# A change to a kernel

A Trainium2 kernel in raw Bass. Each change is traced through the code before it is run; then its result is given, and at the end why.

## The inputs

From the reference program:

~~~python
D_MODEL = 1024
BATCH = 1
SEQ = 512
DEPTH = 2
N_MIXERS = 2
N_A_LAYERS = (DEPTH + 1) // 2
N_B_LAYERS = DEPTH // 2
DIL_CONFIGS = ((128, 1), (512, 4), (2048, 16))
N_GROUPS = len(DIL_CONFIGS)
A_HEADS = 8
A_HEAD_DIM = 128
A_WIDTH = A_HEADS * A_HEAD_DIM
A_QKV_COLS = 3 * N_GROUPS * A_WIDTH
B_HEADS = 8
Q_LORA = 256
KV_LORA = 128
NOPE_DIM = 128
ROPE_DIM = 64
V_DIM = 128
QK_DIM = NOPE_DIM + ROPE_DIM
B_IN_COLS = Q_LORA + KV_LORA + ROPE_DIM
D_FF = 4 * D_MODEL
ROPE_THETA = 10000.0
EPS = 1e-6
Q_BLOCK = 128
NEG_FILL = -1e30
POOL_WINDOWS = (2, 4, 8, 16)
N_POOL_GROUPS = 4
POOL_GROUP_DIM = D_MODEL // 16
POOL_WIDTH = N_POOL_GROUPS * POOL_GROUP_DIM
HEAD_DIM = 64
N_Q_HEADS = D_MODEL // 128
N_KV_HEADS = 2
GROUP = N_Q_HEADS // N_KV_HEADS
Q_WIDTH = N_Q_HEADS * HEAD_DIM
KV_WIDTH = N_KV_HEADS * HEAD_DIM
WINDOW = 128
ROT_DIM = HEAD_DIM // 4
ROPE_THETA_2 = 500000.0
CONV_WIDTH = D_MODEL // 4
CONV_K = 3
N_BRANCHES = 3
FFN_K = 3
ALPHA = (2 * DEPTH) ** 0.25
def setup_inputs(seed=0):
    out = dict(first_inputs(seed))
    for name, value in second_inputs(seed + 1).items():
        if name != "x":
            out[name + "_2"] = value
    return out
def setup_inputs(seed=0):
    import zlib
    import numpy as np
    out = dict(_drawn_inputs(seed))
    spreads = {}
    factors = {'a_q_gain': 6.308,
     'a_k_gain': 5.762,
     'b_q_a_gain': 8.0,
     'b_kv_a_gain': 2.864,
     'b_q_gain': 8.0,
     'b_k_gain': 8.0,
     'pool_scale_2': 2.824,
     'attn_sinks_2': 59.568}
    for name, (base, spread) in spreads.items():
        noise = np.random.default_rng([zlib.crc32(name.encode()), seed]).standard_normal(out[name].shape)
        drawn = base * np.exp(spread * noise) if base else spread * noise
        out[name] = __import__('jax').numpy.asarray(drawn.astype(out[name].dtype))
    for name, factor in factors.items():
        out[name] = (out[name] * factor).astype(out[name].dtype)
    return out
~~~

## The kernel

This version passes the check below. Parts that the changes do not touch are left out, as marked.

~~~python
from contextlib import ExitStack, contextmanager
import numpy as np
import concourse.bass as bass
from concourse import mybir
F32 = mybir.dt.float32
F32R = mybir.dt.float32r
BF16 = mybir.dt.bfloat16
I32 = mybir.dt.int32
ALU = mybir.AluOpType
ACT = mybir.ActivationFunctionType
AX_X = mybir.AxisListType.X
P = 128
S = 512
D = 1024
KT = D // P
SLAB = 1024
# ... lines 17 to 20 left out
NSQ = 4
A_HEADS, A_GROUPS = 8, 3
# ... lines 23 to 25 left out
UP_SETS = D_FF2 // P // 2
DEPTH2 = 2
ALPHA = float((2 * 2) ** 0.25)
A_SCALE = 128.0 ** -0.5
B_SCALE = 192.0 ** -0.5
H_SCALE = 64.0 ** -0.5
# ... lines 32 to 42 left out
L_POOL, L_CONV, L_LN1G, L_LN1B, L_LN2G, L_LN2B, L_SINK = 0, 2, 8, 16, 24, 32, 40
L_TAPS = 48
N_LPAR = L_TAPS + 3 * 4 * UP_SETS
L_MIX = N_LPAR
N_LALL = N_LPAR + 2 * P
A_PAIR = dict(slab=18, group=6, sq=12, qk=12)
M_STEPS, M_PER = 32, 8
def m_round_at(pair):
    return max(M_PER * (pair - 1) - 1, 0)
def m_at(j, lag):
# ... lines 53 to 63 stand in the diff
    def __add__(self, k):
        return Pos(self.n + k, self.terms)
    def inside(self, per, i):
# ... lines 67 to 69 left out
    def value(self, k=0):
        v = self.n + k
        for per, i in self.terms:
            v = i * per + v
        return v
# ... lines 75 to 83 left out
        self.at = {name: Pos(0) for name in self.NAMES}
    def take(self, name, k=1):
        at = self.at[name]
        self.at[name] = at + k
        return at
# ... lines 89 to 117 left out
def add_waits(eng, sem, pos, k=0):
    if pos.terms or pos.n + k > 0:
        eng.wait_ge(sem, pos.value(k))
def block_program(nc, n_slabs, x_in, weights, consts, tables, masks_a, swaps_a, gains, table_h, layer_in, posn, out):
    with ExitStack() as ctx:
        def sb(name, shape, dt=F32):
            return ctx.enter_context(nc.sbuf_tensor(name, shape, dt))
        def sem(name):
            return ctx.enter_context(nc.semaphore(name))
        XT = sb("XT", [P, KT, S])
        HH = sb("HH", [P, KT, S], F32R)
        HL = sb("HL", [P, KT, S], F32R)
        MH = sb("MH", [P, KT, S], F32R)
        ML = sb("ML", [P, KT, S], F32R)
# ... lines 132 to 136 left out
        lpar = sb("lpar", [P, N_LALL])
# ... lines 138 to 140 left out
        arena = sb("arena", [P, 44 * S + 256])
        arena_r = nc.alloc_sbuf_tensor_at("arena_r", [P, 44 * S + 256], F32R, offset=arena_at)
        def tiles_r(at, n):
            return arena_r[:, at * S:(at + n) * S]
        def tiles(at, n=1):
            return arena[:, at * S:(at + n) * S]
        def tiles3(at, n):
            return tiles(at, n).rearrange("p (n s) -> p n s", s=S)
# ... lines 149 to 156 left out
        sq = tiles3(7, NSQ)
# ... lines 158 to 184 left out
        vM2 = tuple(tiles(at, 2).rearrange("p (t s) -> p t s", s=256) for at in (40, 9))
        rs_k = (tiles3(13, 2), tiles3(23, 20)[:, 0:20:19, :])
        smM, pTM = tuple(tiles(18 + n) for n in range(3)), tiles3(21, 2)
        XS = tiles3(26, 8)
        XS4 = XS.rearrange("p (n k) s -> p n k s", k=2)
        SH = tiles_r(34, 6).rearrange("p (m n t) -> p m n t", m=3, n=4)
        SL = tiles_r(5, 6).rearrange("p (m n t) -> p m n t", m=3, n=4)
        x_sum = [tiles(at, 2).rearrange("p (n t) -> p n t", n=4) for at in (40, 5, 7, 9)]
# ... lines 193 to 200 stand in the diff
        mask_h = arena[:, 4 * S:4 * S + 256]
        posf = tiles(22)
# ... lines 203 to 205 left out
        wsum = arena[:, 8 * S:8 * S + 2 * UP].rearrange("p (n s) -> p n s", s=UP)
        pooled = tiles3(11, 2)
        mg = tiles3(5, 8)
        ycv = tiles3(5, 8)
        hfH = tiles3(13, NHF)
        xc, gb = tiles3(16, 2), tiles3(18, 2)
        sg = tiles3(16, 4)
# ... lines 213 to 218 stand in the diff
        kzH = tiles3(32, 2)
        vzH = tiles(34, 2).rearrange("p (h t s) -> p h t s", h=2, s=P)
        vtH = tiles(36)
        smH = tiles3(36, 3)
# ... lines 223 to 240 left out
        split_src, split_hi, split_done = sem("split_src"), sem("split_hi"), sem("split_done")
# ... lines 242 to 265 left out
        ln_var, x_final = sem("ln_var"), sem("x_final")
        ln_last, ln_sum, sq_half = sem("ln_last"), sem("ln_sum"), sem("sq_half")
        off_ready, centred = sem("off_ready"), sem("centred")
        rs_half, src_half, hi_half = sem("rs_half"), sem("src_half"), sem("hi_half")
        dve_held, pe_held = sem("dve_held"), sem("pe_held")
# ... lines 271 to 276 stand in the diff
            eng.sem_inc(sem, 1)
        def bank(g, n):
# ... lines 279 to 307 left out
        def tw_bank(g, n):
            return ps[:, 4 * g.mod(2) + n, :].rearrange("p (n t) -> p n t", t=256)
# ... lines 310 to 328 left out
        def _(sp):
# ... lines 330 to 355 left out
        def _(pool):
# ... lines 357 to 367 left out
        def _(act):
# ... lines 369 to 384 left out
            def high_parts(first, k, widths=(SLAB,)):
                for j in range(k):
                    w = widths[j % len(widths)]
                    high_part(first + j, w)
                    less_high_part(first + j, w)
            def set_of(nslab, between=None, at=0, done=0):
                g, s = c.take("group"), c.take("slab", nslab)
                if done:
                    high_parts(s + (SLOTS + done), nslab - done)
                elif between is not None:
                    high_parts(s + SLOTS, at)
                    between()
                    high_parts(s + (SLOTS + at), nslab - at)
                else:
                    high_parts(s + SLOTS, nslab)
                return g, s + (nslab - 1)
            def write_high(dst, src, s):
                act.wait_ge(split_src, s.value(1))
                act_f(dst, src, ACT.Copy).then_inc(split_hi, 1)
# ... lines 404 to 555 left out
            def a_pair(pair, before, second):
                q = c.take("qk", 12)
                if pair:
                    g0, last = a_finish(pair - 1, before)
# ... lines 560 to 562 left out
                g1, last = a_next(g0, n0, q)
                n1 = a_results(g1, 1, last, lambda: high_parts(last + SLOTS, 1))
                g2, last = a_next(g1, n1, q + 4)
                n2 = a_results(g2, 2, last, lambda: high_parts(last + SLOTS, 1))
                g, last = a_next(g2, n2, q + 8)
                wait_used(act, last)
                act_f(vA[:, :, :], ps[:, 4 * g.mod(2):4 * g.mod(2) + 4, :], ACT.Copy).then_inc(acc_free[g.mod(2)], FREE)
# ... lines 570 to 577 left out
                act_f(vB[64:P, 0:4, :], src[0:64], ACT.Copy)
                act_f(vB[0:64, 1:5, :], src[64:P], ACT.Copy).then_inc(ap_v, 1)
                high_parts(s + (SLOTS + 1), 1)
                return g
# ... lines 582 to 590 stand in the diff
                act.drain()
                act.wait_ge(split_done, sp.value(2 * i))
                act_f(hf2, tw_out, ACT.Square)
                act_f(MH[:, 2 * i:2 * i + 2, :], tw_out, ACT.Square).then_inc(split_hi, 2)
            def scaled_highs(last_up, layer):
# ... lines 596 to 598 left out
                act_f(HH[:, 1:KT:2, 256:S], XS[:, 1:KT:2, 256:S], ACT.Copy).then_inc(xs_hi, 1)
            def sum_high(n, layer):
                act.wait_ge(xs_sum, 4 * layer + n + 1)
                if n == 0:
                    dst = HH[:, 0:KT:2, 256:S]
                else:
# ... lines 605 to 611 stand in the diff
                        s = c.take("split", 4)
                        for t in range(4):
                            wait_taken(act, g, t + 1)
                            if t >= NHF:
                                act.wait_ge(split_done, (s + t).value(1 - NHF))
                            else:
                                add_waits(act, split_done, s, 0)
                            act_f(hf[:, t % NHF, :], relu[:, t % 2, :], ACT.Square)
                            act_f(MH[:, 4 * half + t, :], relu[:, t % 2, :], ACT.Square).then_inc(split_hi, 1)
# ... lines 621 to 624 left out
                    high_parts(s0 + 13, 3)
                def twist_quarter(q):
                    s, k, sp = c.take("slab", 8), k0 + 4 * (q - 1), c.take("split", 8)
# ... lines 628 to 634 stand in the diff
                        twist_square(k, i, sp)
                    high_parts(s + 12, 4)
                for q in range(4):
# ... lines 638 to 660 left out
            _, last = a_finish(A_HEADS // 2 - 1, before)
# ... lines 662 to 692 left out
            def m_gained(b, n, first, pair, gain):
                return act_f(m_in[pair % 2][:, first:first + n, :], ps[:, b:b + n, :], ACT.Identity,
                             scale=par[:, gain:gain + 1])
# ... lines 696 to 795 left out
            def closing(nslab, beta, end=False):
                g, s, gl = c.take("group"), c.take("slab", nslab) + SLOTS, c.take("group")
                n, ln = c.take("sq", KT), c.take("ln")
# ... lines 799 to 823 left out
                for k, at in enumerate(HALVES):
# ... lines 825 to 827 left out
                    act_f(rsH[:, at], rsH[:, at], ACT.Exp, scale=-0.5).then_inc(ts_ready if k else rs_half, 1)
                p = c.take("split", KT)
                if not end:
                    act.wait_ge(src_half, ln.value(1))
                    act_f(HH[:, 0, first], XT[:, 0, first], ACT.Identity, bias=lpar[:, beta:beta + 1])\
                        .then_inc(hi_half, 1)
                for t in range(KT):
                    act.wait_ge(split_src, (p + t).value(1))
                    bias = lpar[:, beta + t:beta + t + 1]
                    if t == 0 and not end:
                        act_f(HH[:, 0, second], XT[:, 0, second], ACT.Identity, bias=bias).then_inc(split_hi, 1)
                        less_high_part(s + (nslab - 2))
                        continue
                    if end:
                        act_f(XT[:, t, :], XT[:, t, :], ACT.Identity, bias=bias).then_inc(x_final, 1)
                        continue
                    act_f(HH[:, t, :], XT[:, t, :], ACT.Identity, bias=bias).then_inc(split_hi, 1)
                    if t in (1, 4, 6):
# ... lines 846 to 855 stand in the diff
                    for t in range(4):
                        tap = L_TAPS + 4 * (2 * UP_SETS + first + k) + t
                        act_f(ycv[:, yb + t, :], bank(g, t), ACT.Identity, scale=lpar[:, tap:tap + 1])\
                            .then_inc(y_ready, 1)
                    for t in range(2):
                        wait_taken(act, g, t + 1)
                        act_f(silu[:, t, :], ycv[:, yb + t, :], ACT.Silu).then_inc(silu_ready, 1)
                    for t in range(2):
                        write_high(MH[:, 2 * k + t, :], hfH[:, t, :], s + t)
# ... lines 865 to 871 stand in the diff
                g, last = set_of(4, done=2 if layer else 0)
                act.wait_ge(h_ready, hl.value(1))
                act.dma_start(lpar[:, :], layer_in[layer]).then_inc(layer_load, 16)
                wait_used(act, last)
                for dst, t in ((u[:, 0, 16:UP], 0), (u[:, 1, 16:UP], 1), (xc[:, 0, :], 2), (xc[:, 1, :], 3)):
                    act_f(dst, bank(g, t), ACT.Copy).then_inc(acc_free[g.mod(2)], 1)
                g, last = set_of(2)
                wait_used(act, last)
                act_f(qh[:, 4, :], bank(g, 0), ACT.Copy).then_inc(kq_ready, 1)
                act_f(vtH, bank(g, 1), ACT.Copy).then_inc(vt_ready, 1)
                gkv = g
                def values_out():
                    act.wait_ge(vt_turned, hl.value(1))
                    vps = bank(gkv, 2).rearrange("p (t s) -> p t s", s=P)
                    act_f(vzH[:, 0, :, 0:64], vps[:, :, 0:64], ACT.Copy).then_inc(acc_free[gkv.mod(2)], 1)
                    act_f(vzH[:, 1, :, 64:P], vps[:, :, 64:P], ACT.Copy).then_inc(acc_free[gkv.mod(2)], 2)
                g, last = set_of(4, values_out, 2)
# ... lines 889 to 891 left out
                g, last = set_of(4)
# ... lines 893 to 907 left out
                def exp_heads(j, a):
# ... lines 909 to 912 left out
                    for h in range(2):
                        op = act_f(smH[:, j % 3, h * w:(h + 1) * w], smH[:, j % 3, h * w:(h + 1) * w], ACT.Exp,
                                   scale=H_SCALE, bias=col[:, b + 16 + h:b + 17 + h],
# ... lines 916 to 975 left out
        def _(pe):
# ... lines 977 to 1002 left out
            def features(nslab, xh, xl, ready, first=0, n_tiles=4, width=512, per_slab=2, between=None, at=1, inside=None,
                         high_ready=None):
                n_k = nslab * per_slab
                def body(g, slot, k, kt):
                    if kt == 0 and high_ready is not None:
                        for n, at in enumerate(HALVES):
                            high_ready(n)
                            for t in range(n_tiles):
                                for w in (wh, wl):
                                    mm(bank(g, t)[:, at], w[:, slot, t * P:(t + 1) * P], xh[:, first, at],
                                       start=n == 0 and w is wh, stop=False, skip_group_check=True)
                        ready(0)
                        for t in range(n_tiles):
                            mm(bank(g, t), wh[:, slot, t * P:(t + 1) * P], xl[:, first, :], start=False, stop=False,
                               skip_group_check=True)
                        return None
                    ready(kt)
                    for t in range(n_tiles):
                        at = k * width + t * P
                        for w, x in ((wh, xh), (wh, xl), (wl, xh)):
                            op = mm(bank(g, t), w[:, slot, at:at + P], x[:, first + kt, :],
                                    start=(kt == 0 and w is wh and x is xh), stop=(kt == n_k - 1 and w is wl),
                                    skip_group_check=high_ready is not None)
                    return op
                return slab_set(nslab, per_slab, body, between, at, inside)
# ... lines 1028 to 1102 left out
            def a_output(g, pair, unit):
# ... lines 1104 to 1108 left out
                for _, half, layout, i, _, _ in steps:
                    for b in range(2):
# ... lines 1111 to 1115 left out
                        first, last = unit % 4 == half == b == 0, unit % 4 == 3 and half == b == 1
# ... lines 1117 to 1127 left out
            def a_pair(pair, ready, again, between, before):
# ... lines 1129 to 1133 left out
                g2 = features(4, HH, HL, nothing, inside=lambda kt: a_sums(g1, 3 * pair + 1, kt))
                tokens(4, 2, 512, lambda x, kt, t: x[:, kt, t:S:4], inside=lambda kt: a_sums(g2, 3 * pair + 2, kt))
                gs = c.take("group")
                a_scores(gs, pair, 0, q)
# ... lines 1138 to 1144 stand in the diff
                    x_hi, x_lo = right
                    w_hi_lo = left
                    for n, (w, x) in enumerate(((0, x_hi), (0, x_lo), (1, x_hi))):
                        op = mm(tw_bank(g, at // 2)[:, at % 2, :], w_hi_lo[w], x, start=opens and n == 0,
                                stop=closes and n == 2, skip_group_check=True)
                    return op
                for j in range(2):
                    slot = (s + j).mod(SLOTS)
                    wait_low(s + j)
                    for p in range(2):
                        n = 2 * j + p
                        opens, closes = n == 0, n == 3
                        def given(block):
                            at = 256 * block + P * p
                            return wh[:, slot, at:at + P], wl[:, slot, at:at + P]
                        def made(m):
                            return (t_hi[k % 2][:, m, j, P * p:P * p + P], t_lo[k % 2][:, m, j, P * p:P * p + P])
# ... lines 1162 to 1180 stand in the diff
                for q in range(4):
                    s = c.take("split", 8)
                    if q == 0:
                        features(4, HH, HL, split_ready(s1), between=norm_sum, at=2)
                        scale_read()
                        features(4, HH, HL, nothing)
                    else:
# ... lines 1188 to 1194 stand in the diff
            g = c.take("group")
            pe.wait_ge(warm_ready, 1)
            for _ in range(6):
                mm(bank(g, 3), warm[:, 0:P], warm, start=True, stop=True)
            s1, s2 = c.take("split", KT), c.take("split", KT)
# ... lines 1200 to 1222 left out
            s1 = c.take("split", KT)
# ... lines 1224 to 1235 left out
            s1 = c.take("split", 3)
# ... lines 1237 to 1359 left out
            def closing(nslab, xh, xl, end=False):
                g, s, gl = c.take("group"), c.take("slab", nslab), c.take("group")
                ln, n = c.take("ln"), c.take("sq", KT)
# ... lines 1363 to 1412 left out
            def high_of(s, ln=None):
                def wait(half):
                    if half == 0 and ln is not None:
                        pe.wait_ge(hi_half, ln.value(1))
                    else:
                        pe.wait_ge(split_hi, s.value(1))
# ... lines 1419 to 1428 stand in the diff
            for layer in turns(c, DEPTH2, H_LAYER):
                hl = c.take("hl")
                entered = c.at["split"] + (-KT)
                features(4, HH, HL, split_ready(entered),
                         high_ready=high_of(entered, c.at["ln"] + (-1) if layer else None))
                def rotate(g, first, n):
                    for t in range(n):
                        pe.wait_ge(kq_ready, hl.times(5).value(first + t + 1))
                        mm(bank(g, t), rot_w, qh[:, (first + t + 4) % 5, :], start=True, stop=True).then_inc(rot_done, 1)
                def turn_values(g):
                    pe.wait_ge(vt_ready, hl.value(1))
# ... lines 1440 to 1485 left out
                def transpose(j):
                    if j > 0:
                        pe.wait_ge(att_c, (a + j).value(0))
                    pe.wait_ge(att_n, (a + j).value(1))
                    for b in range(blocks(j)):
                        op = nc.tensor.transpose(h_turned(gate, b * P, P), smH3[j % 3][:, b * P:(b + 1) * P], ident)
                    op.then_inc(att_t, 1)
# ... lines 1493 to 1505 left out
                done = gate_tiles(8, GATE_LEAD - 8)
                for i in range(H_STEPS + 3):
                    if i < H_STEPS:
                        score(i)
                    done = gate_tiles(done, gate_tiles_at(i))
# ... lines 1511 to 1529 left out
        def _(dve):
# ... lines 1531 to 1621 left out
            def residual(nslab, half, scale=None):
                g, s = c.take("group"), c.take("slab", nslab)
                dve.drain()
                wait_used(dve, s + (nslab - 1))
                for t in range(4):
                    x = XT[:, 4 * half + t, :]
                    if scale is None:
                        op = v.tensor_tensor(x, bank(g, t), x, ALU.add)
                    else:
                        op = v.scalar_tensor_tensor(out=x, in0=x, scalar=scale, in1=bank(g, t), op0=ALU.mult, op1=ALU.add)
                    op.then_inc(acc_free[g.mod(2)], 1)
# ... lines 1633 to 1743 left out
            def twist_raw(k, s):
                n = s.mod(SLOTS)
                for m in range(2):
                    dve.wait_ge(w_load[n + m], s.div(SLOTS).times(16).value(16))
                dve.drain()
                b12, b11, b21, b22 = (raw[:, n:n + 2, 256 * m:256 * m + 256] for m in range(4))
                v.tensor_tensor(t_raw[:, 0], b12, b11, ALU.subtract)
                v.tensor_tensor(t_raw[:, 1], b22, b12, ALU.subtract)
                dve.drain()
                v.tensor_tensor(t_raw[:, 2], b22, t_raw[:, 0], ALU.subtract)
                dve.drain()
                v.tensor_tensor(t_raw[:, 3], b21, t_raw[:, 2], ALU.subtract).then_inc(tw_raw, 1)
# ... lines 1756 to 1773 stand in the diff
                at = slice(2 * i, 2 * i + 2)
                v.tensor_tensor(ML[:, at, :], hf2, MH[:, at, :], ALU.subtract).then_inc(split_done, 2)
# ... lines 1776 to 1781 left out
            def input_sums(layer):
                x11, x21 = XS4[:, :, 0, 0:256], XS4[:, :, 0, 256:S]
                x12, x22 = XS4[:, :, 1, 0:256], XS4[:, :, 1, 256:S]
                s1, s2, s3, s4 = x_sum
                v.tensor_tensor(s1, x21, x22, ALU.add).then_inc(xs_sum, 1)
                dve.drain()
                v.tensor_tensor(s2, s1, x11, ALU.subtract).then_inc(xs_sum, 1)
                v.tensor_tensor(s3, x11, x21, ALU.subtract).then_inc(xs_sum, 1)
                dve.drain()
                v.tensor_tensor(s4, x12, s2, ALU.subtract).then_inc(xs_sum, 1)
# ... lines 1792 to 1797 left out
                v.tensor_tensor(HL[:, 0:KT:2, 256:S], s1, HH[:, 0:KT:2, 256:S], ALU.subtract).then_inc(xs_done, 1)
                for m, raw_sum in enumerate((s2, s3, s4)):
# ... lines 1800 to 1812 stand in the diff
                        if i == 1:
                            twist_low(k + 3)
                        twist_hidden(i, sp)
                def first_quarter():
                    for half in range(2):
                        g, last = skip_set(4)
# ... lines 1819 to 1822 left out
                        dve.sem_inc(split_src, 4)
                        wait_used(dve, last)
                        for t in range(5):
                            if t < 4:
                                if t >= 2:
                                    dve.wait_ge(split_hi, (s + t).value(-1))
# ... lines 1829 to 1872 left out
            g, last = skip_set(4)
# ... lines 1874 to 2011 left out
            def copy_low(s, first):
                for t in range(4):
                    dve.wait_ge(split_hi, (s + t).value(first + 1))
                    v.tensor_tensor(HL[:, first + t, :], XT[:, first + t, :], HH[:, first + t, :], ALU.subtract)\
                        .then_inc(split_done, 1)
            stream = c.at["split"] + 32
            ffn(lambda: copy_low(stream, 0), 1)
            c.take("split", KT)
            copy_low(stream, 4)
# ... lines 2021 to 2030 stand in the diff
                ln, ts, n = c.take("ln"), c.take("ts"), c.take("sq", KT)
                x = [XT[:, t, :] for t in range(KT)]
# ... lines 2033 to 2039 left out
                dve.wait_ge(ln_mean, ln.value(1))
                for t in range(4):
                    v.tensor_tensor(x[t], x[t], bank(gl, 0), ALU.subtract).then_inc(ln_x, 1)
# ... lines 2043 to 2101 left out
                dve.wait_ge(rs_half, ln.value(1))
                scaled(0, first).then_inc(src_half, 1)
                dve.wait_ge(ts_ready, ts.value(1))
                scaled(0, second).then_inc(split_src, 1)
                for t in range(KT):
                    if t + 1 < KT:
                        if end and t + 1 >= 4:
                            dve.wait_ge(centred, t + 1 - 3)
                        scaled(t + 1).then_inc(split_src, 1)
# ... lines 2111 to 2115 left out
                        low(t)
                    dve.drain()
                if end:
# ... lines 2119 to 2130 stand in the diff
                    yb = 4 * (k % 2)
                    def tap(w, t):
                        at = L_TAPS + 4 * (w * UP_SETS + first + k) + t
                        return lpar[:, at:at + 1]
                    for w in (1, 0):
                        for t in range(4):
                            if w:
                                dve.wait_ge(y_ready, n.times(4).value(t + 1))
                            y = ycv[:, yb + t, 2 - w:S]
                            op = v.scalar_tensor_tensor(out=y, in0=bank(g, t)[:, 0:S - 2 + w], scalar=tap(w, t), in1=y,
                                                        op0=ALU.mult, op1=ALU.add)
                            if not w:
                                op.then_inc(acc_free[g.mod(2)], 1)
                        dve.drain()
                    def make(t, tile):
# ... lines 2146 to 2151 stand in the diff
            for layer in turns(c, DEPTH2, H_LAYER):
                hl = c.take("hl")
                g0, _ = skip_set(4)
                gkv, _ = skip_set(2)
                gq, _ = skip_set(4)
                g1, _ = skip_set(4)
                gate, _ = skip_set(4)
                c.take("group")
# ... lines 2160 to 2165 stand in the diff
                    src, n_levels = u[:, t, :], 2 + 2 * t
                    for level in range(n_levels):
                        w = 1 << level
                        rows = slice(64, P) if level == n_levels - 1 else slice(0, P)
# ... lines 2170 to 2178 left out
                for n, t in enumerate((4, 0, 1, 2, 3)):
                    g = gq if t < 4 else gkv
                    dve.wait_ge(rot_done, hl.times(5).value(n + 1))
# ... lines 2182 to 2196 left out
                for w in (2, 1, 0):
                    for t in range(2):
                        tap = lpar[:, L_CONV + 2 * w + t:L_CONV + 2 * w + t + 1]
# ... lines 2200 to 2242 left out
                def low_part(j):
                    dve.wait_ge(att_h, (a + j).value(1))
                    h, lo = out_at(j)
                    v.tensor_tensor(lo, out_raw[:, (j % 4) * P:(j % 4 + 1) * P], h, ALU.subtract).then_inc(low_done, 1)
# ... lines 2247 to 2261 left out
                for half in range(2):
                    for b, k in enumerate((1, 2, 1)):
                        if half or b:
                            gg, _ = skip_set(4)
                        g, last = skip_set(k)
# ... lines 2267 to 2278 left out
                        for t in range(5):
# ... lines 2280 to 2282 left out
                            if t >= 1:
                                m = mg[:, half * 4 + t - 1, :]
                                op = v.tensor_tensor(m, m, sqH[:, t - 1, :], ALU.add)
                                if b == 2:
                                    op.then_inc(split_src, 1)
# ... lines 2288 to 2294 left out
                for first, sets in H_PARTS:
                    up_part(first, sets)
                closing(sets, None, L_LN2G, L_LN2B, layer == DEPTH2 - 1)
# ... lines 2298 to 2306 stand in the diff
    k, n = w.shape
    kt, per = k // P, SLAB // width
    w = w.reshape(kt // per if kt >= per else 1, min(kt, per), P, n // width, width)
    w = w.transpose(3, 0, 2, 1, 4).reshape(-1, P, min(kt, per) * width)
    out = np.zeros((w.shape[0], P, SLAB), w.dtype)
    out[:, :, :w.shape[2]] = w
    return out
def weight_stream(a):
    out = []
    w = a["a_w_qkv"][0].reshape(D, 3, A_GROUPS, A_HEADS, P)
    for pair in range(A_HEADS // 2):
# ... lines 2318 to 2333 left out
    for pair in range(B_HEADS // 2):
# ... lines 2335 to 2340 left out
    for layer in range(DEPTH2):
# ... lines 2342 to 2352 left out
        for half in range(2):
            at = slice(512 * half, 512 * half + 512)
            for b in range(3):
                out.append(slabs(gates[:, b, at], 512))
                out.append(slabs(branches[b][:, at], 512))
        out.append(slabs(a["w_o_2"][layer], 512))
# ... lines 2359 to 2365 stand in the diff
    f = np.float32
    c = np.zeros((P, N_CONST), f)
# ... lines 2368 to 2418 left out
    for layer in range(2):
# ... lines 2420 to 2432 left out
    for layer in range(DEPTH2):
# ... lines 2434 to 2439 left out
        for at, name in ((L_LN1G, "ln1_g_2"), (L_LN1B, "ln1_b_2"), (L_LN2G, "ln2_g_2"), (L_LN2B, "ln2_b_2")):
# ... lines 2441 to 2473 left out
~~~

## The check

Each version is built for the chip and then run in the instruction-level simulator with its race detector on. The run must end, and the outputs must be finite and agree with the reference within bounds. A version can fail by a data race, a semaphore race, a deadlock, NaN or inf, wrong values, a read of memory that it has not written, or a refusal by the build. The simulator fills memory that was never written with NaN and refuses most reads of bytes that still belong to an earlier tile. The race detector takes semaphore waits and drains, with what follows from them, as order. Queue order serves between TensorE's matmuls and transposes, except in the row-tile case below; on another engine it does not order a compute instruction's write after an earlier compute instruction's read, whatever the distance. It also counts as data races, when nothing orders them, two engines on one PSUM bank and 32-partition quadrant, reads included; two matmuls from different row tiles of one tiling mode into one bank and quadrant; and two Pool instructions in which different Q7 cores both read or both write the same 16 partitions, the cores being counted from each operand's start partition. A wait on an engine's compute instruction covers its earlier compute instructions. Most reads of SBUF or PSUM bytes last written under another tensor's name are refused, padding included.

## Change 1, to the kernel above

~~~diff
--- before.py
+++ after.py
@@ -53,11 +53,14 @@
     for pair in range(1, M_STEPS // M_PER):
         if j == m_round_at(pair) + lag:
             return pair
-H_PARTS = ((0, 3), (3, 4), (7, 4))
+H_PARTS = ((0, 3), (3, 2), (5, 2), (7, 4))
+H_TWIST = ((3, 2), (5, 2))
 H_STEPS = 16
 HALVES = (slice(0, 256), slice(256, 512))
 GATE_LEAD = 14
-H_LAYER = dict(slab=120, group=38, split=4 + 8 + 8 + 2 * UP_SETS + 8, att=16, hl=1, sq=16, ln=2, ts=2, up=UP_SETS)
+H_SUMS = sum(sets for _, sets in H_TWIST)
+H_LAYER = dict(slab=120, group=40 + H_SUMS, split=4 + 8 + 8 + 2 * UP_SETS + 8, att=16, hl=1, sq=16, ln=2, ts=2,
+               up=UP_SETS - H_SUMS, tw=2 * H_SUMS)
 class Pos:
     def __init__(self, n, terms=()):
         self.n, self.terms = n, tuple(terms)
@@ -193,8 +196,8 @@
         t_raw = tiles(14, 4).rearrange("p (m j c) -> p m j c", m=4, j=2)
         t_hi, t_lo = (tuple(tiles_r(at + 8 * n, 4).rearrange("p (m j c) -> p m j c", m=4, j=2)
                             for n in range(2)) for at in (18, 22))
-        tw = arena[:, 40 * S:44 * S].rearrange("p (n t) -> p n t", t=256)
-        tw_out = arena[:, 40 * S:40 * S + 2 * S].rearrange("p (n s) -> p n s", s=S)
+        tw_ffn, tw_up = (tiles(at, 3).rearrange("p (n t) -> p n t", t=256) for at in (40, 9))
+        tw_out, up_out = tiles3(40, 2), tiles3(9, 2)
         hf2 = tiles3(11, 2)
         cosH, sinH = tiles(0), tiles(1)
         invc = tiles3(2, 2)
@@ -213,6 +216,12 @@
         silu = tiles3(16, 2)
         gc, cy = tiles3(20, 2), tiles3(22, 2)
         sqH = tiles3(20, 4)
+        up_y, up_silu, up_hf = tiles3(5, 2), tiles(7), tiles(8)
+        up_raw = [tiles(at, 2).rearrange("p (n t) -> p n t", t=S) for at in (26, 28, 30, 32)]
+        rest = arena_r[:, 12 * S:18 * S].rearrange("p (n t) -> p n t", t=S)[:, 0:6:5, :]
+        up_sums = [(MH[:, 6:8, :], ML[:, 6:8, :])] + [
+            tuple(tiles_r(at, 2).rearrange("p (n t) -> p n t", t=S) for at in pair) for pair in ((34, 36), (38, 40))] + [
+            (tiles_r(42, 2).rearrange("p (n t) -> p n t", t=S), rest)]
         CP = 2 + S
         cx = arena[:, 24 * S:24 * S + 2 * CP].rearrange("p (n s) -> p n s", s=CP)
         qh = tiles3(27, 5)
@@ -271,6 +280,8 @@
         xs_ready, xs_sum, xs_hi, xs_done = sem("xs_ready"), sem("xs_sum"), sem("xs_hi"), sem("xs_done")
         tw_raw, tw_hi, tw_low, tw_sum = sem("tw_raw"), sem("tw_hi"), sem("tw_low"), sem("tw_sum")
         tw_first, tw_copied = sem("tw_first"), sem("tw_copied")
+        up_sum, up_hi, up_done = sem("up_sum"), sem("up_hi"), sem("up_done")
+        up_tap, up_a, up_gate = sem("up_tap"), sem("up_a"), sem("up_gate")
         y_ready, silu_ready = sem("y_ready"), sem("silu_ready")
         block = ctx.enter_context(nc.Block())
         def held(eng, sem):
@@ -582,9 +593,9 @@
             def twist_high(k):
                 act.wait_ge(tw_raw, k + 1)
                 act_f(t_hi[k % 2], t_raw, ACT.Copy).then_inc(tw_hi, 1)
-            def twist_copy(k, g):
+            def twist_copy(k, g, tw):
                 act.wait_ge(tw_first, k + 1)
-                act_f(tw[:, 7], tw_bank(g, 0)[:, 0], ACT.Copy).then_inc(tw_copied, 1)
+                act_f(tw[:, 5], tw_bank(g, 0)[:, 0], ACT.Copy).then_inc(tw_copied, 1)
             def twist_square(k, i, sp):
                 act.wait_ge(tw_sum, k + i + 1)
                 act_f(tw_out, tw_out, ACT.Relu)
@@ -605,7 +616,7 @@
                     dst = SH[:, n - 1]
                 act_f(dst, x_sum[n], ACT.Copy).then_inc(xs_hi, 1)
             def ffn(between, layer):
-                s0, k0 = c.at["slab"], 12 * layer
+                s0, k0 = c.at["slab"], c.take("tw", 12).n
                 def first_quarter():
                     for half in range(2):
                         g, last = set_of(4, *((enter_scale, 3) if half == 0 else ()))
@@ -628,7 +639,7 @@
                     g = c.take("group", TWIST_SETS)
                     for i in range(TWIST_SETS):
                         high_parts(s + (4 + 2 * i), 1)
-                        twist_copy(k + i, g + i)
+                        twist_copy(k + i, g + i, tw_ffn)
                         high_parts(s + (5 + 2 * i), 1)
                         if i < 2:
                             twist_high(k + 2 + i)
@@ -846,10 +857,61 @@
                         high_part(s + (nslab - 1 + t // 3))
                     if t in (2, 5, 7):
                         less_high_part(s + (nslab - 1 + t // 3))
+            def up_sum_highs(n):
+                for m in range(4):
+                    act.wait_ge(up_sum, n + m + 1)
+                    act_f(up_sums[m][0], up_raw[m], ACT.Copy).then_inc(up_hi, 1)
+            def up_twisted(first, sets):
+                k, g, s, sp = c.take("tw", 2 * sets).n, c.take("group", 2 * sets), c.take("slab", 4 * sets), \
+                    c.take("split", 2 * sets)
+                high_parts(s + 4, 1)
+                twist_copy(k, g, tw_up)
+                high_parts(s + 5, 1)
+                for i in range(2 * sets):
+                    if i < 2 * sets - 2:
+                        twist_high(k + 2 + i)
+                    act.wait_ge(tw_sum, k + i + 1)
+                    for t in range(2):
+                        tap = L_TAPS + 4 * (2 * UP_SETS + first + i // 2) + 2 * t + i % 2
+                        act_f(up_y[:, t, :], up_out[:, t, :], ACT.Identity, scale=lpar[:, tap:tap + 1])\
+                            .then_inc(up_tap, 1)
+                    more = i + 1 < 2 * sets
+                    if more:
+                        high_parts(s + (6 + 2 * i), 1)
+                    act.wait_ge(up_a, k + i - 23)
+                    act_f(up_silu, up_y[:, 0, :], ACT.Silu).then_inc(up_gate, 1)
+                    if more:
+                        twist_copy(k + i + 1, g + (i + 1), tw_up)
+                    write_high(MH[:, i, :], up_hf, sp + i)
+                    if more:
+                        high_parts(s + (7 + 2 * i), 1)
+            def down_before_twist():
+                k = c.at["tw"].n
+                c.take("group")
+                n = c.take("slab", 2)
+                high_parts(n + 4, 2)
+                twist_high(k)
+                c.take("group")
+                n = c.take("slab", 2)
+                high_parts(n + 4, 1)
+                twist_high(k + 1)
+                high_parts(n + 5, 1)
             def up_part(first, sets):
+                if (first, sets) in H_TWIST:
+                    up_twisted(first, sets)
+                    if (first + sets, sets) in H_TWIST:
+                        down_before_twist()
+                    else:
+                        set_of(sets)
+                        set_of(sets)
+                    return
                 for k in range(sets):
                     n = c.take("up")
-                    g, last = set_of(4, done=0 if first or k else 2)
+                    if first == 0 and k == 2:
+                        at = 2 * (c.at["tw"].n - 24) // H_SUMS
+                        g, last = set_of(4, lambda: up_sum_highs(at), 3)
+                    else:
+                        g, last = set_of(4, done=0 if first or k else 2)
                     wait_used(act, last)
                     s = c.take("split", 2)
                     yb = 4 * (k % 2)
@@ -865,7 +927,14 @@
                 if first == H_PARTS[-1][0]:
                     log_and_exp()
                 set_of(sets)
-                if first != H_PARTS[-1][0]:
+                if first == 0:
+                    twist_high(c.at["tw"].n)
+                    c.take("group")
+                    s = c.take("slab", sets)
+                    high_parts(s + 4, 2)
+                    twist_high(c.at["tw"].n + 1)
+                    high_parts(s + 6, sets - 2)
+                elif first != H_PARTS[-1][0]:
                     set_of(sets)
             for layer in turns(c, DEPTH2, H_LAYER):
                 hl = c.take("hl")
@@ -1138,7 +1207,14 @@
                 g = tokens(2, 4, 256, lambda x, kt, t: x[:, kt, t * P:(t + 1) * P], lambda: a_scores(gs, pair, 1, q))
                 a_exchange(g, pair)
                 return g
-            def twist_set(k):
+            def ffn_sums(m, n):
+                if m == 0:
+                    return HH[:, 2 * n, 256:S], HL[:, 2 * n, 256:S]
+                return SH[:, m - 1, n, :], SL[:, m - 1, n, :]
+            def layer_sums(m, n):
+                at = slice(256 * (n % 2), 256 * (n % 2) + 256)
+                return tuple(x[:, n // 2, at] for x in up_sums[m])
+            def twist_set(k, sums):
                 g, s = c.take("group"), c.take("slab", 2)
                 wait_set_free(pe, g)
                 def product(at, left, right, opens, closes):
@@ -1162,19 +1238,17 @@
                         def plain(t, odd):
                             at = slice(256 * t, 256 * t + 256)
                             return HH[:, 2 * n + odd, at], HL[:, 2 * n + odd, at]
-                        def summed_x(m):
-                            return (SH[:, m, n, :], SL[:, m, n, :])
                         op = product(0, given(1), plain(0, 0), opens, closes)
                         if closes:
                             op.then_inc(tw_first, 1)
                         product(2, given(2), plain(0, 1), opens, False)
-                        product(7, given(3), summed_x(2), opens, False)
+                        product(7, given(3), sums(3, n), opens, False)
                         if n == 0:
                             pe.wait_ge(tw_low, k + 1)
                         product(6, made(3), plain(1, 1), False, closes)
-                        product(5, made(0), plain(1, 0), opens, False)
-                        product(3, made(2), summed_x(0), False, closes)
-                        op = product(4, made(1), summed_x(1), False, closes)
+                        product(5, made(0), sums(0, n), opens, False)
+                        product(3, made(2), sums(1, n), False, closes)
+                        op = product(4, made(1), sums(2, n), False, closes)
                     op.then_inc(w_used, 1)
             def ffn(layer):
                 s1 = c.take("split", KT)
@@ -1188,7 +1262,7 @@
                         if q == 1:
                             pe.wait_ge(xs_done, 5 * layer + 5)
                         for i in range(TWIST_SETS):
-                            twist_set(12 * layer + 4 * (q - 1) + i)
+                            twist_set(c.take("tw").n, ffn_sums)
                     features(4, MH, ML, split_ready(s))
                     features(4, MH, ML, nothing)
             pe.sem_inc(w_used, SLOTS)
@@ -1419,10 +1493,18 @@
                 return wait
             def up_part(first, sets, ready, high_ready=None):
                 s = c.at["split"]
-                for k in range(sets):
-                    features(4, HH, HL, ready, high_ready=None if k else high_ready)
-                    c.take("split", 2)
-                    c.take("up")
+                if (first, sets) in H_TWIST:
+                    at = c.at["tw"].n - 24
+                    if at % (2 * H_SUMS) == 0:
+                        pe.wait_ge(up_done, 4 * (at // (2 * H_SUMS)) + 4)
+                    for i in range(2 * sets):
+                        twist_set(c.take("tw").n, layer_sums)
+                    c.take("split", 2 * sets)
+                else:
+                    for k in range(sets):
+                        features(4, HH, HL, ready, high_ready=None if k else high_ready)
+                        c.take("split", 2)
+                        c.take("up")
                 features(sets, MH, ML, split_ready(s))
                 if first != H_PARTS[-1][0]:
                     features(sets, MH, ML, nothing)
@@ -1756,18 +1838,19 @@
             def twist_low(k):
                 dve.wait_ge(tw_hi, k + 1)
                 v.tensor_tensor(t_lo[k % 2], t_raw, t_hi[k % 2], ALU.subtract).then_inc(tw_low, 1)
-            def twist_sums(k):
+            def twist_sums(k, tw):
                 g, s = c.take("group"), c.take("slab", 2)
                 wait_used(dve, s + 1)
                 free = acc_free[g.mod(2)]
                 dve.wait_ge(tw_copied, k + 1)
-                v.tensor_tensor(tw[:, 0:5:4], tw[:, 7:8].broadcast_to((P, 2, 256)), tw_bank(g, 1), ALU.add)\
+                v.tensor_tensor(tw[:, 0:5:4], tw[:, 5:6].broadcast_to((P, 2, 256)), tw_bank(g, 1), ALU.add)\
                     .then_inc(free, 2)
                 dve.drain()
-                v.tensor_tensor(tw[:, 5:7], tw[:, 4:5].broadcast_to((P, 2, 256)), tw_bank(g, 2), ALU.add)
-                dve.drain()
-                v.tensor_tensor(tw[:, 1:3], tw[:, 5:7], tw_bank(g, 3), ALU.add).then_inc(free, 1)
-                v.tensor_tensor(tw[:, 3], tw[:, 5], tw_bank(g, 2)[:, 1], ALU.add).then_inc(free, 1)
+                v.tensor_tensor(tw[:, 1:3], tw[:, 4:5].broadcast_to((P, 2, 256)), tw_bank(g, 2), ALU.add)
+                dve.drain()
+                v.tensor_tensor(tw[:, 3], tw[:, 1], tw_bank(g, 2)[:, 1], ALU.add).then_inc(free, 1)
+                dve.drain()
+                v.tensor_tensor(tw[:, 1:3], tw[:, 1:3], tw_bank(g, 3), ALU.add).then_inc(free, 1)
                 dve.drain().then_inc(tw_sum, 1)
             def twist_hidden(i, sp):
                 dve.wait_ge(split_hi, sp.value(2 * i + 2))
@@ -1800,13 +1883,13 @@
                     dve.wait_ge(xs_hi, n + m + 3)
                     v.tensor_tensor(SL[:, m], raw_sum, SH[:, m], ALU.subtract).then_inc(xs_done, 1)
             def ffn(after_first, layer):
-                k0, s0 = 12 * layer, c.at["slab"]
+                k0, s0 = c.take("tw", 12).n, c.at["slab"]
                 def twist_quarter(q):
                     k, sp = k0 + 4 * (q - 1), c.take("split", 8)
                     s = c.at["slab"]
                     dve.sem_inc(split_src, 8)
                     for i in range(TWIST_SETS):
-                        twist_sums(k + i)
+                        twist_sums(k + i, tw_ffn)
                         if i == 0:
                             twist_low(k + 2)
                             twist_raw(k + 3, s + 6)
@@ -2021,10 +2104,6 @@
             dve.sem_inc(split_src, KT)
             dve.wait_ge(trig_ready, 1)
             v.tensor_scalar(cosH, cosH, cst[:, C_ISROT:C_ISROT + 1], cst[:, C_NOTROT:C_NOTROT + 1], ALU.mult, ALU.add)
-            v.memset(kzH[64:P, 0, :], 0.0)
-            v.memset(kzH[0:64, 1, :], 0.0)
-            v.memset(vzH[:, 0, :, 64:P], 0.0)
-            v.memset(vzH[:, 1, :, 0:64], 0.0)
             dve.drain().then_inc(h_ready, 1)
             def closing(nslab, scale, gamma, beta, end=False):
                 g, s, gl = c.take("group"), c.take("slab", nslab), c.take("group")
@@ -2119,12 +2198,67 @@
                     return
                 for t in range(KT):
                     bias = lpar[:, beta + t:beta + t + 1]
-                    if gamma == L_LN1G:
-                        op = v.tensor_scalar(x[t], x[t], bias, ALPHA, ALU.add, ALU.mult)
+                    v.tensor_scalar(x[t], x[t], bias, None, ALU.add).then_inc(x_final, 1)
+            def up_input_sums(n):
+                x11, x21, x12, x22 = (XT[:, odd:KT:2, at].rearrange("p (a b) t -> p a b t", b=2)
+                                      for odd in range(2) for at in HALVES)
+                s1, s2, s3, s4 = (x.rearrange("p a (b t) -> p a b t", b=2) for x in up_raw)
+                dve.drain()
+                v.tensor_tensor(s1, x21, x22, ALU.add).then_inc(up_sum, 1)
+                dve.drain()
+                v.tensor_tensor(s2, s1, x11, ALU.subtract).then_inc(up_sum, 1)
+                v.tensor_tensor(s3, x11, x21, ALU.subtract).then_inc(up_sum, 1)
+                dve.drain()
+                v.tensor_tensor(s4, x12, s2, ALU.subtract).then_inc(up_sum, 1)
+                for m in range(4):
+                    dve.wait_ge(up_hi, n + m + 1)
+                    v.tensor_tensor(up_sums[m][1], up_raw[m], up_sums[m][0], ALU.subtract).then_inc(up_done, 1)
+            def up_twisted(first, sets):
+                k, s, sp = c.take("tw", 2 * sets).n, c.at["slab"], c.take("split", 2 * sets)
+                def low_part(i):
+                    dve.wait_ge(split_hi, (sp + i).value(1))
+                    v.tensor_tensor(ML[:, i, :], up_hf, MH[:, i, :], ALU.subtract).then_inc(split_done, 1)
+                for i in range(2 * sets):
+                    twist_sums(k + i, tw_up)
+                    if i:
+                        low_part(i - 1)
+                    if i < 2 * sets - 2:
+                        twist_low(k + 2 + i)
+                    for t in range(2):
+                        dve.wait_ge(up_tap, 2 * (k + i - 24) + t + 1)
+                        for w in (1, 0):
+                            at = L_TAPS + 4 * (w * UP_SETS + first + i // 2) + 2 * t + i % 2
+                            y = up_y[:, t, 2 - w:S]
+                            if not w:
+                                dve.drain()
+                            v.scalar_tensor_tensor(out=y, in0=up_out[:, t, 0:S - 2 + w], scalar=lpar[:, at:at + 1], in1=y,
+                                                   op0=ALU.mult, op1=ALU.add)
+                        done = dve.drain()
+                        if t == 0:
+                            done.then_inc(up_a, 1)
+                    if i < 2 * sets - 3:
+                        twist_raw(k + 3 + i, s + (6 + 2 * i))
+                    dve.wait_ge(up_gate, k + i - 23)
+                    v.tensor_tensor(up_hf, up_silu, up_y[:, 1, :], ALU.mult).then_inc(split_src, 1)
+                low_part(2 * sets - 1)
+            def down_before_twist(sets, scale):
+                k, s = c.at["tw"].n, c.at["slab"] + 2 * sets
+                twist_raw(k, s)
+                residual(sets, 0, scale)
+                twist_low(k)
+                twist_raw(k + 1, s + 2)
+                twist_low(k + 1)
+                residual(sets, 1, scale)
+                twist_raw(k + 2, s + 4)
+            def up_part(first, sets):
+                if (first, sets) in H_TWIST:
+                    up_twisted(first, sets)
+                    if (first + sets, sets) in H_TWIST:
+                        down_before_twist(sets, None)
                     else:
-                        op = v.tensor_scalar(x[t], x[t], bias, None, ALU.add)
-                    op.then_inc(x_final, 1)
-            def up_part(first, sets):
+                        residual(sets, 0)
+                        residual(sets, 1)
+                    return
                 for k in range(sets):
                     n = c.take("up")
                     g, _ = skip_set(4)
@@ -2146,6 +2280,11 @@
                         dve.wait_ge(silu_ready, n.times(2).value(t + 1))
                         return v.tensor_tensor(tile, silu[:, t, :], ycv[:, yb + 2 + t, :], ALU.mult)
                     split(2, make, hfH, parts(MH, ML, 2 * k))
+                    if first == 0 and k == 1:
+                        up_input_sums(2 * (c.at["tw"].n - 24) // H_SUMS)
+                if first == 0:
+                    down_before_twist(sets, ALPHA)
+                    return
                 residual(sets, 0)
                 if first != H_PARTS[-1][0]:
                     residual(sets, 1)
@@ -2160,6 +2299,10 @@
                 for t in range(2):
                     v.memset(u[:, t, 0:16], 0.0)
                     v.memset(cx[:, t, 0:2], 0.0)
+                v.memset(kzH[64:P, 0, :], 0.0)
+                v.memset(kzH[0:64, 1, :], 0.0)
+                v.memset(vzH[:, 0, :, 64:P], 0.0)
+                v.memset(vzH[:, 1, :, 0:64], 0.0)
                 dve.drain()
                 for t in range(2):
                     wait_taken(dve, g0, t + 1)
@@ -2298,9 +2441,13 @@
                 dve.drain().then_inc(h_ready, 1)
 FFN_AT = (80, 164)
 TWIST_SETS = 4
-TWISTED = {at + 16 * q + j for at in FFN_AT for q in (1, 2, 3) for j in range(8)}
+H_AT = tuple(228 + 120 * layer + 54 for layer in range(2))
+FFN_TWISTED = [at + 16 * q + j for at in FFN_AT for q in (1, 2, 3) for j in range(8)]
+UP_TWISTED = [at + 4 * first + 2 * part[0] + j for at in H_AT for part in H_TWIST
+              for first in (part[0],) for j in range(4 * part[1])]
+TWISTED = set(FFN_TWISTED + UP_TWISTED)
 def twisted_slabs(w):
-    v = w.reshape(2, 2, 2, P, TWIST_SETS, 2, P)
+    v = w.reshape(2, 2, 2, P, w.shape[1] // (2 * P), 2, P)
     blocks = np.stack([v[:, :, k, :, :, f] for k, f in ((0, 1), (0, 0), (1, 0), (1, 1))])
     return np.ascontiguousarray(blocks.transpose(4, 1, 3, 0, 2, 5)).reshape(-1, P, SLAB)
 def slabs(w, width):
@@ -2359,7 +2506,12 @@
         up = a["w_up_2"][layer].reshape(D, 2, UP_SETS, 2 * P)
         for first, sets in H_PARTS:
             for k in range(first, first + sets):
-                out.append(slabs(up[:, :, k].reshape(D, 512), 512))
+                w = up[:, :, k].reshape(D, 2, 2, P)
+                if (first, sets) in H_TWIST:
+                    assert sum(len(n) for n in out) == H_AT[layer] + 4 * k + 2 * first
+                    out.append(twisted_slabs(w.transpose(0, 2, 1, 3).reshape(D, 512)))
+                else:
+                    out.append(slabs(w.reshape(D, 512), 512))
             out.append(slabs(a["w_down_2"][layer][2 * P * first:2 * P * (first + sets), :], 512))
     return np.concatenate(out, 0)
 def constants():
~~~

### Trace

1. The diff, hunk by hunk.
 - Constants: the middle up part becomes (3,2),(5,2), both twisted. H_SUMS = 4, group 44, up = UP_SETS-4, tw = 8.
 - Tiles: tw shrinks to six 256-wide blocks, tw_ffn at tiles 40-42 and tw_up at 9-11. up_out is 9-10.
 - New names: up_y 5-6, up_silu 7, up_hf 8, up_raw 26-33. up_sums are MH/ML[6:8], 34/36, 38/40 and 42/rest, where rest is a slice of arena_r.
 - Six new semaphores: up_sum, up_hi, up_done, up_tap, up_a, up_gate.
 - ScalarE: twist_copy gets a tw argument. up_sum_highs, up_twisted and down_before_twist are new.
 - TensorE: twist_set takes a sums function. up_part waits up_done and runs twist sets.
 - VectorE: twist_sums is reordered, up_input_sums, up_twisted and down_before_twist are added, ALPHA moves from closing to residual, and the kzH/vzH memsets move into the layer loop.
 - Host: twisted_slabs is generalised and the weight stream is repacked.

2. Counts per layer. Up slabs: each twisted set used 4 slabs and now uses 2 twist sets of 2, also 4. Down slabs stay at 2 per set over 11 sets, so slab stays 120. Groups: splitting one part adds two down groups, and four sets now take 8 groups instead of 4. 38+2+4 = 44 = 40+H_SUMS. Two split counts per set are unchanged. The "tw" count starts at 24 after two ffn layers of 12, then 32 in layer 1. These close.

3. twist_sums. Block 5 holds the first product. Blocks 0 and 4 = block 5 + bank 1, blocks 1:3 = block 4 + bank 2, block 3 = block 1 + bank 2's second half, then 1:3 += bank 3. A drain stands before each dependent step, including before block 1 is overwritten. The old formulas used 5 and 6 as the temporary and give the same results. acc_free receives 2+1+1 = 4. Closed.

4. Scale. Is ALPHA lost? The old closing applied it after LN1 through `ALU.add, ALU.mult`. Now XT keeps the bare sum with bias, up_input_sums reads that at k == 1 of part 0, and `down_before_twist(sets, ALPHA)` applies `scalar=scale` in both residual halves. Each half is multiplied once, before parts 1 to 3 add. Closed.

5. New semaphores.
 - up_sum: layer 0 has at = 0 and rises to 4. Layer 1 has 2*8//4 = 4, so its waits are 5 to 8.
 - up_done: TensorE waits 4, then 8, at at = 0 and 8.
 - up_tap: VectorE waits 2*(k+i-24)+t+1, which is 1, 2, 3 and so on, against one increment per tap.
 - up_a and up_gate: the value k+i-23 is 1 at k = 24. ScalarE waits up_a, computes Silu and increments up_gate, and VectorE waits for that. No cycle appears.

6. Moved memsets. kzH is tiles 32-33 and vzH is 34-35. Both are now overwritten by t_lo/up_raw and by up_sums, so zeroing them in each layer is needed. They stand before `dve.drain()` and are rewritten under the arena name. Closed as far as the printed lines go.

7. Place of the input sums in time. up_input_sums runs after k = 1, whose ycv uses yb = 4, tiles 9-12. At k = 2, yb = 0 uses tiles 5-8, so tile 12 is free. MH/ML[6:8] is free too, since k = 2 writes indices 4 and 5. up_raw 26-33 is read by VectorE before twist_raw lets ScalarE fill t_hi at 26-29. The sums at 34-43 do not meet t_hi (18-21, 26-29) or t_lo (22-25, 30-33).

8. Which tiles is `rest`? The line is `arena_r[:, 12 * S:18 * S].rearrange("p (n t) -> p n t", t=S)[:, 0:6:5, :]`. Six rows of 512 are tiles 12 to 17. The step of 5 selects rows 0 and 5, so tiles 12 and 17. This is the low part of the fourth sum, up_sums[3][1].

9. Does tile 17 stay untouched until TensorE reads it? `silu = tiles3(16, 2)` covers tiles 16 and 17. up_input_sums writes rest with `v.tensor_tensor(up_sums[m][1], ...)` at m = 3, after k = 1. Then at k = 2 ScalarE runs `act_f(silu[:, t, :], ycv[:, yb + t, :], ACT.Silu)`, and t = 1 replaces tile 17. That write follows wait_taken on a VectorE increment later than the sums, so it is ordered after them and destroys the low part every time.

10. The twist blocks write there as well. `t_raw = tiles(14, 4)` with m = 4 rows of 512 is tiles 14 to 17, and t_raw[:, 3] is tile 17. down_before_twist calls `twist_raw(k, s)`, whose last line writes `t_raw[:, 3]`, then twist_raw(k+1) and (k+2). All are under the name arena. No printed line restores rest afterwards.

11. The read. TensorE's first twist set has k = 24. It waits up_done >= 4, and at n = 0 waits tw_low >= 25, which covers twist_raw(24). For n = 0 and 1, layer_sums(3, n) takes x[:, 0], tile 12, which is intact. For n = 2, `product(7, given(3), sums(3, n), ...)` takes x[:, n // 2] = row 1, so x_lo is arena_r tile 17. Its bytes were last written as arena, by silu and then by t_raw. The check refuses most reads of bytes last written under another tensor's name. With the refusal aside, a slab difference would replace a small low part, and the product would be wrong.

12. Is there also a race? twist_raw(25) stands after twist_low(24) on VectorE. TensorE's first twist set reuses the banks freed by residual(sets, 0), which comes before that. ScalarE makes highs s+4 and s+5 before twist_high(25), and the n = 2 slab is S0+1 = s+4. No printed wait therefore puts the tile 17 read after twist_raw(25), or twist_raw(26) after the read. wait_low's body is left out, so this rests on less than step 11.

13. Other overlaps in the twisted part: up_y, up_silu and up_hf at 5-8 and tw_up at 9-11 do not meet tile 12 or t_raw. The host block order keeps odd and even k-tiles as the ffn does, with `transpose(0, 2, 1, 3)` pairing value and gate tiles for up_out's two rows, and the taps index 2*t + i%2 agrees.

14. Weighing. The fault is the second row of rest on tile 17. The ordered overwrites of step 9 and of twist_raw(24) make the foreign-name read certain on every schedule, at the first twist set of layer 0. The unordered twist_raw(25) write is a race on the same bytes, and wrong values would come only if both checks let it through. The forecast is a refused read of bytes holding another buffer's data, with a reported data race as the nearest alternative.

Verdict before the run: it reads memory that it has not written, or goes out of bounds (chance of passing: 4 in 100).

### Result

The version failed with a data race.

~~~text
RaceCondition: Single-core race (core 0)
READ(arena_r_49) without proper synchronization with prior op WRITE(arena) which is DVE instruction #1707, but this READ is only synchronized with DVE instructions through #1703.
Prior Instruction I-24028 : DVE TensorTensor out=[dt.float32@arena_set+8704:[[22784, 128], [1, 512]]] in=[dt.float32@raw_set+2560:[[4096, 128], [1024, 2], [1, 256]], dt.float32@arena_set+8192:[[22784, 128], [1, 512]]] op=AluOpType.subtract  update:S[tw_raw]++1
Current Instruction I-15933 :  PE Matmult out=[dt.float32@ps_set+3840:[[4096, 128], [1, 256]]] in=[dt.float32r@arena_r_49_set+8704:[[22784, 128], [1, 256]], dt.float32r@wh_set+1792:[[4096, 128], [1, 128]]] start_tensor_calc=False stop_tensor_calc=False tile_size=(128, 128) tile_position=(0, 0) 
~~~

## Trying a fix

Steps 8 to 12 found it: offset 8704 is tile 17; DVE #1707 writes `t_raw[:, 3]`, the matmul reads `rest` row 1, synchronized only through #1703. `rest` needs tiles 12 and 13; the up parts' hidden rows must then leave 13, for 14 and 15.

~~~diff
--- before.py
+++ after.py
@@ -219,5 +219,6 @@
         up_y, up_silu, up_hf = tiles3(5, 2), tiles(7), tiles(8)
         up_raw = [tiles(at, 2).rearrange("p (n t) -> p n t", t=S) for at in (26, 28, 30, 32)]
-        rest = arena_r[:, 12 * S:18 * S].rearrange("p (n t) -> p n t", t=S)[:, 0:6:5, :]
+        up_hid = tiles3(14, 2)
+        rest = tiles_r(12, 2).rearrange("p (n t) -> p n t", t=S)
         up_sums = [(MH[:, 6:8, :], ML[:, 6:8, :])] + [
             tuple(tiles_r(at, 2).rearrange("p (n t) -> p n t", t=S) for at in pair) for pair in ((34, 36), (38, 40))] + [
@@ -924,5 +925,5 @@
                         act_f(silu[:, t, :], ycv[:, yb + t, :], ACT.Silu).then_inc(silu_ready, 1)
                     for t in range(2):
-                        write_high(MH[:, 2 * k + t, :], hfH[:, t, :], s + t)
+                        write_high(MH[:, 2 * k + t, :], up_hid[:, t, :], s + t)
                 if first == H_PARTS[-1][0]:
                     log_and_exp()
@@ -2280,5 +2281,5 @@
                         dve.wait_ge(silu_ready, n.times(2).value(t + 1))
                         return v.tensor_tensor(tile, silu[:, t, :], ycv[:, yb + 2 + t, :], ALU.mult)
-                    split(2, make, hfH, parts(MH, ML, 2 * k))
+                    split(2, make, up_hid, parts(MH, ML, 2 * k))
                     if first == 0 and k == 1:
                         up_input_sums(2 * (c.at["tw"].n - 24) // H_SUMS)
~~~

Tiles 12 and 13 now lie outside `silu`, `t_raw`, `tw_up` and the first half of `ycv` used at k = 2, so the low part survives until TensorE reads it. The hidden rows on 14 and 15 end before `twist_raw` drains and writes there. The risk is a left-out view on tile 13 or 15, the body of `split`, or another fault in the large change that this race hid. A pass is more likely than not. Chance of passing: 77 in 100.

The patched version passed the check.

The patched version passed: the reported race is gone and no further fault showed. It was not run on a chip. The patch cures the fault: `rest` keeps its own tiles until the twist sets read it. No wait is added and no part of the change is given up. "`rest` needs tiles 12 and 13" is one choice; moving both writers off tile 17 would also clear this read. The claim about tiles 14 and 15 leans on the left-out body of `split`.

## Why change 1 failed

The deciding rule comes from the check's text and the message: a write by one engine and an access by another to the same SBUF bytes need an order that follows from semaphore waits or drains. Before the change there was no `rest`, so this read did not exist.

A chip would compute wrong values: by the code, ordered writes already leave weight differences in the row, whatever the race does.

The trace in hindsight. The forecast kind of failure was wrong, though steps 8 to 12 found the right bytes, both overwriting buffers and the very read in the message.

Step 12 found the race but discounted it: "this rests on less than step 11". It held the race back because the body of `wait_low` was left out. The printed order was enough to rank it higher: `twist_low(k)`, then `twist_raw(k + 1, s + 2)`, against `pe.wait_ge(tw_low, k + 1)`, the latest VectorE point that a printed TensorE wait reaches. Only an unseen wait could have ordered that write and the read.

Step 14 then set a certain foreign-name read above the race. Both attach to the same first read of row 1, and the run reported the missing order. The step assumed, without support, that the name check speaks first. Whether that refusal would have followed was not run.

The ordered overwrite by `silu` on tile 17, step 9, is real by the code; the patched version does not have it. The counts of groups, slabs and semaphores in steps 2 and 5 hold.

To carry over. When a new long-lived buffer is fitted between scratch tiles, list the tiles each strided row selects and compare them with every scratch writer until the last read. If any such writer is ordered neither before nor after a read of the buffer by another engine, and runs ahead of it in the simulator as DVE #1707 did here, forecast a data race on that read, even where an earlier ordered write has already spoiled the bytes.
